# A change to a kernel

A Trainium2 kernel in raw Bass. Each change is traced through the code before it is run; then its result is given, and at the end why.

## The inputs

From the reference program:

~~~python
D_MODEL = 1024
BATCH = 1
SEQ = 256
DEPTH = 2
GRID_W = 64
CTX_LEN = 256
EPS = 1e-6
M_HEADS = 4
M_DH = D_MODEL // M_HEADS
M_WIDTH = M_HEADS * M_DH
M_CHUNK = 128
A_HEADS = 8
A_DH = D_MODEL // (2 * A_HEADS)
A_WIDTH = A_HEADS * 2 * A_DH
Q_BLOCK = 128
ROPE_BASE = 10000.0
H_WIDTH = D_MODEL
H_EMB = 33
H_FFN = 64
H_DECAY_MIN_PCT = 0.3
H_DECAY_MAX_PCT = 1.5
SHORT_CONV = 3
N_EXPERTS = 32
N_GROUPS = 4
TOPK_GROUPS = 1
TOP_K = 2
D_EXPERT = 512
MOE_BLOCK = 128
IN_SPLITS = (M_WIDTH, M_WIDTH, M_WIDTH, M_WIDTH, 4 * M_HEADS,
             A_WIDTH, A_WIDTH, A_WIDTH,
             H_WIDTH, H_WIDTH, H_WIDTH,
             3 * D_MODEL)
D_IN = sum(IN_SPLITS)
kernel_name = 'hybrid_mlstm_diffattn_hyena_moe_dit'
~~~

The reference program's inputs, by name, type and shape:

~~~text
x: float32 [1, 256, 1024]
c: float32 [1, 1024]
ctx: float32 [1, 256, 1024]
c_ctx: float32 [1024]
mod_w: float32 [2, 1024, 6144]
mod_b: float32 [2, 6144]
norm1_g: float32 [2, 1024]
norm2_g: float32 [2, 1024]
w_in: float32 [2, 1024, 13328]
merge_b: float32 [2, 3072]
m_conv_w: float32 [2, 3, 2048]
m_conv_b: float32 [2, 2048]
m_gate_b: float32 [2, 16]
m_norm_g: float32 [2, 256]
a_qnorm_g: float32 [2, 64]
a_knorm_g: float32 [2, 64]
a_lambda: float32 [2, 4, 64]
a_subln_g: float32 [2, 128]
h_conv_w: float32 [2, 3, 3072]
h_conv_b: float32 [2, 3072]
h_ffn_w1: float32 [2, 33, 64]
h_ffn_b1: float32 [2, 64]
h_ffn_w2: float32 [2, 64, 64]
h_ffn_b2: float32 [2, 64]
h_ffn_w3: float32 [2, 64, 2048]
h_freq: float32 [2, 64]
h_decay: float32 [2, 2048]
h_bias: float32 [2, 1024]
w_br_m: float32 [2, 1024, 1024]
w_br_a: float32 [2, 1024, 1024]
w_br_h: float32 [2, 1024, 1024]
w_out: float32 [2, 1024, 1024]
router_w: float32 [1024, 32]
router_b: float32 [32]
e_w1: float32 [2, 32, 1024, 512]
e_w3: float32 [2, 32, 1024, 512]
e_w2: float32 [2, 32, 512, 1024]
~~~

## The kernel

This version passes the check below. Parts that the changes do not touch are left out, as marked.

~~~python
import math
from contextlib import ExitStack, contextmanager
import numpy as np
import concourse.bass as bass
from concourse import mybir
P = 128
D = 1024
KC = D // P
SEQ = 256
NTOK = 2 * SEQ
DEPTH = 2
EPS = 1e-6
M_HEADS, M_DH = 4, 256
A_HEADS, A_DH = 8, 64
N_EXP, N_GRP, D_EXP, TOP_K = 32, 4, 512, 2
# ... lines 16 to 33 left out
C_QG, C_KG, C_SUB, C_MN = 208, 209, 210, 211
# ... lines 35 to 48 left out
class Early:
# ... lines 50 to 52 left out
    def issue(self, sp, i, dst, src):
        sp.dma_start(dst, src).then_inc(self.sems[i], 16)
# ... lines 55 to 63 left out
class Transfers:
# ... lines 65 to 67 left out
    def issue(self, sp, i, dst, src):
        sp.dma_start(dst, src).then_inc(self.sems[i], 16)
# ... lines 70 to 72 left out
class Chain:
    def __init__(self, eng, sem, base=0):
        self.eng, self.sem, self.base, self.n = eng, sem, base, 0
    def then(self, ins):
# ... lines 77 to 109 left out
def split_accumulate(pe, out, lhs, rhs, n, before=None):
# ... lines 111 to 144 left out
    t0, ns = spans(l)
# ... lines 146 to 181 left out
    for dst, src in filter_consts(K, 0)[2:4]:
        K.first.issue(act, 9, dst, src)
def load_first(sp, K):
    for dst, src in filter_consts(K, 0)[:2]:
        K.first.issue(sp, 12, dst, src)
    K.first.issue(sp, 5, K.X[:, :, :], K.A["xT"])
    for dst, src in filter_consts(K, 0)[4:6]:
# ... lines 189 to 191 left out
    for dst, src in ((K.modb, K.A["d_modb"]), (K.ident, K.A["d_ident"])):
# ... lines 193 to 199 left out
    for dst, src in constants:
# ... lines 201 to 208 left out
def stage_norm_filter(nc, K, l):
# ... lines 210 to 213 left out
    with stage(nc, *names) as (consts_in, late_consts_in, ones_set, tanh_done, silu_done, modulated, rows_copied, mod_turned, mod_step, layer_done, sin_in, sin_done,
# ... lines 215 to 232 left out
        pieces = [(tt, n) for n in (2, 3, 0, 1) for tt in range(2)]
# ... lines 234 to 240 left out
        K.mix_ahead = following = Ahead(nc, f"hyena{l}")
# ... lines 242 to 261 left out
        def _(act):
            def square():
                for k in range(KC):
                    act.activation(K.H[:, k, :], K.X[:, k, :], ACT.Square).then_inc(x_squared, 1)
# ... lines 266 to 282 left out
            act.wait_ge(chain, delta_step)
# ... lines 284 to 298 left out
            act.activation(rstd, total, ACT.Ln, scale=1.0 / D, bias=K.eps).then_inc(rooted, 1)
            act.wait_ge(rooted, 1)
            act.activation(rstd, rstd, ACT.Exp, scale=-0.5).then_inc(rooted, 1)
# ... lines 302 to 343 left out
        def _(pe):
# ... lines 345 to 399 left out
            pe.wait_ge(rooted, 1)
# ... lines 401 to 419 left out
        def _(v):
            ch = Chain(v, chain)
            def magnitudes():
                v.scalar_tensor_tensor(out=delta, in0=delta, scalar=-1.0, in1=delta, op0=ALU.mult, op1=ALU.max).then_inc(chain, 1)
# ... lines 424 to 477 left out
            v.wait_ge(rooted, 2)
# ... lines 479 to 525 left out
def stage_hyena(nc, K, l):
    t0, ns = spans(l)
# ... lines 528 to 530 left out
    with stage(nc, *names) as (tile_in0, tile_in1, tile_used, projected, centred, convolved, z_ready, z_turned,
# ... lines 532 to 537 left out
        K.merge_ahead = ahead = Ahead(nc, f"merge{l}2")
# ... lines 539 to 708 left out
        def _(v):
# ... lines 710 to 719 left out
            def convolve(ch, u, s, j):
                src, dst = seqs(projection(j, s)), seqs((x0[s], x1, vv)[j])
# ... lines 722 to 726 left out
                v.scalar_tensor_tensor(out=dst[:, :, 0:SEQ - 1], in0=src[:, :, 1:],
                                       scalar=K.cols[:, l, bass.ds(u + (C_HCW + 48 + 8 * j), 1)],
                                       in1=dst[:, :, 0:SEQ - 1], op0=ALU.mult, op1=ALU.add).then_inc(convolved, 1)
# ... lines 730 to 801 left out
    t0, ns = spans(l)
# ... lines 803 to 811 left out
        K.mix_ahead = following = Ahead(nc, f"mix{l}{branch}")
# ... lines 813 to 1025 left out
def stage_out(nc, K, l):
    t0, ns = spans(l)
    nt = ns * SEQ
    with stage(nc, "tile_in0", "tile_in1", "projected", "added", "squared", "summed", "w_rounded", "w_split", "y_rounded",
# ... lines 1030 to 1050 left out
        def _(pe):
            pe.sem_inc(added, 4 * ns)
            for u in range(KC // 2):
# ... lines 1054 to 1056 left out
                for c in range(2):
                    pe.wait_ge(added, (u * 2 + c + 1) * ns)
# ... lines 1059 to 1062 left out
            for k in range(KC):
                pe.wait_ge(squared, k + 1)
                last = pe.matmul(K.ps[:, 4, t0:], K.ones, K.H[:, k, t0:], start=(k == 0), stop=(k == KC - 1))
            last.then_inc(summed, 1)
        @block.scalar
        def _(act):
# ... lines 1069 to 1082 left out
            for u in range(KC // 2):
                for c in range(2):
                    act.wait_ge(added, (u * 2 + c + 5) * ns)
                    act.activation(K.H[:, u * 2 + c, t0:], K.X[:, u * 2 + c, t0:], ACT.Square).then_inc(squared, 1)
                if u + 2 < KC // 2:
                    weights(u + 2)
            act.wait_ge(squared, KC)
        @block.vector
        def _(v):
# ... lines 1092 to 1103 left out
            def tile(u, s):
                for c in range(2):
                    v.wait_ge(projected, u * 2 + c + 1)
                    for q in range(2 - ns, 2):
                        x = K.X[:, bass.ds(u * 2 + c, 1), q * SEQ:q * SEQ + SEQ].rearrange("p a t -> p (a t)")
                        v.scalar_tensor_tensor(out=x, in0=K.ps[:, 2 * s + c, q * SEQ - t0:q * SEQ - t0 + SEQ],
                                               scalar=K.mod[:, bass.ds(u * 2 + (48 * l + G1 + c), 1), q:q + 1].rearrange("p a b -> p (a b)"),
                                               in1=x, op0=ALU.mult, op1=ALU.add).then_inc(added, 1)
# ... lines 1112 to 1115 left out
            v.wait_ge(added, ns * (KC + 4))
def stage_attention(nc, K, l):
    t0, ns = spans(l)
# ... lines 1119 to 1122 left out
    names = ("consts_in", "tile_in0", "tile_in1", "lam_step", "lam_sum", "q_projected", "k_projected", "v_projected",
             "squared", "v_copied", "summed", "rooted", "normed", "rotated", "roped", "scored", "maxed", "exped",
             "weighted", "turned", "copied", "mixed", "o_squared", "o_summed", "o_rooted", "unit_out", "chain", "acts",
             "root_logs", "o_logs", "w_rounded", "w_split", "vt_copied", "v_turned")
    with stage(nc, *names) as (consts_in, tile_in0, tile_in1, lam_step, lam_sum, q_projected, k_projected, v_projected,
                               squared, v_copied, summed, rooted, normed, rotated, roped, scored, maxed, exped,
                               weighted, turned, copied, mixed, o_squared, o_summed, o_rooted, unit_out, chain,
                               acts, root_logs, o_logs, w_rounded, w_split, vt_copied, v_turned), nc.Block() as block:
        tile_in = [tile_in0, tile_in1]
        raw = [K.ring(s).rearrange("p (j k c) -> p j k c", j=3, k=KC) for s in range(2)]
        K.merge_ahead = ahead = Ahead(nc, f"merge{l}1")
# ... lines 1134 to 1149 left out
        lam = K.f(146, 8)
        prod = K.f(147, 2)[0:A_DH, :]
# ... lines 1152 to 1157 stand in the diff
            sp.dma_start(rope, K.A["d_rope"]).then_inc(consts_in, 16)
            def load(u, s):
# ... lines 1160 to 1167 left out
        def _(pe):
# ... lines 1169 to 1189 left out
            def project(u, j, ks, done, ahead_of=None):
                if 0 in ks:
                    pe.wait_ge(w_split, u * 3 + (j + 2))
                last = products(j, starts[j], ks, ahead_of)
# ... lines 1194 to 1202 stand in the diff
                pe.wait_ge(normed, u * 2 + 2)
                pe.wait_ge(o_rooted, u)
# ... lines 1205 to 1233 left out
            def step(u, s, first=False, more=True):
# ... lines 1235 to 1239 left out
                    o_sums(u - 1)
                v(0, 1, 2, 3)
# ... lines 1242 to 1248 stand in the diff
                        gate_products(pe, K, l, 1, ahead, 0, range(4 * n, 4 * n + 4))
                    if n == nq - 1:
                        for piece in pieces[nq:]:
# ... lines 1252 to 1275 left out
        def _(act):
# ... lines 1277 to 1294 left out
            def square(u, j):
                act.wait_ge((q_projected, k_projected)[j], u + 1)
                act.activation(sq[j][:, starts[j]:], K.ps[:, j, starts[j]:], ACT.Square).then_inc(squared, 1)
# ... lines 1298 to 1313 left out
            def o_root(u):
                act.wait_ge(o_summed, u + 1)
                act.wait_ge(unit_out, u)
                act.activation(ors[:, t0:], K.ps[:, 3, t0:], ACT.Ln, scale=1.0 / P, bias=K.eps).then_inc(o_logs, 1)
# ... lines 1318 to 1328 stand in the diff
                if more:
                    copy_v(u + 1)
# ... lines 1331 to 1335 left out
                for n in range(1, nq):
                    exps(u, n)
                    copy(u, n - 1)
                    if n == 1 and more:
                        values(u + 1, 1 - s)
# ... lines 1341 to 1350 stand in the diff
                    weights(u + 2, s, 1, q_projected)
                    weights(u + 2, s, 2, k_projected)
            for j in range(3):
# ... lines 1354 to 1361 stand in the diff
            step(0, 0, first=True)
            with act.Fori(0, KC // 2 - 2) as i:
# ... lines 1364 to 1366 left out
            step(KC - 2, 0, then=False)
# ... lines 1368 to 1370 left out
        def _(v):
# ... lines 1372 to 1391 left out
            def weights(u, s, j):
                v.wait_ge(w_rounded, u * 3 + (j + 1))
# ... lines 1394 to 1401 stand in the diff
                v.wait_ge(rotated, u + 1)
                for j in range(2):
                    lat = qk[j][s][:, SEQ:]
                    ch.then(v.tensor_tensor(tmp[j], K.ps[:, 3, j * SEQ:j * SEQ + SEQ], rope[:, 1, :], ALU.mult))
                    ch.then(v.tensor_tensor(lat, lat, rope[:, 0, :], ALU.mult))
# ... lines 1407 to 1412 left out
                for n, (q0, keys) in enumerate(qtiles):
                    v.wait_ge(scored, u * nq + n + 1)
                    ch.then(v.tensor_reduce(st[:, n, 2, :], K.ps[:, 4:6, 0:keys], AX.X, ALU.max))
# ... lines 1416 to 1420 left out
                    ch.then(v.reciprocal(st[:, n, 3, :], st[:, n, 1, :]))
                    ch.wait()
                    ch.then(v.tensor_tensor(st[:, n, 3, 1:2], st[:, n, 3, 1:2], lam[:, 3:4], ALU.mult))
# ... lines 1424 to 1427 left out
                    ch.then(v.tensor_scalar(w[n % 2][:, 0:keys], pr[n % 2][:, 0, 0:keys], st[:, n, 3, 0:1], None, ALU.mult))
# ... lines 1429 to 1431 left out
                    if n == 1 and then:
                        weights(u + 2, s, 0)
                if then:
# ... lines 1435 to 1442 left out
            unit(KC - 2, 0, then=False)
            unit(KC - 1, 1, then=False, last=True)
# ... lines 1445 to 1448 left out
def stage_mlstm(nc, K, l):
    t0, ns = spans(l)
# ... lines 1451 to 1457 left out
    with stage(nc, *names) as (raw_in0, raw_in1, w_rounded, w_split, qk_projected, centred, tapped, tanhed, qk_ready, v_projected,
# ... lines 1459 to 1475 left out
        K.merge_ahead = ahead = Ahead(nc, f"merge{l}0")
# ... lines 1477 to 1485 left out
        LAST = M_HEADS - 1
# ... lines 1487 to 1514 left out
        def _(pe):
# ... lines 1516 to 1574 left out
            def mix(h):
                for n, (t, d) in enumerate(outs):
# ... lines 1577 to 1580 left out
                    src = sources(t, d)
                    bank = K.ps[:, 4 + n % 4, 0:257]
                    accumulate(pe, bank, lambda i: W[d][:, src[i], t * P:t * P + P], lambda i: V[:, src[i], :],
                               len(src)).then_inc(summed, 1)
            def turn(h):
                pe.wait_ge(scaled, h * NT + NT)
                pe.wait_ge(tapped, min(h + 2, LAST) * 4 + 2)
# ... lines 1588 to 1609 left out
            pe.wait_ge(o_tanhed, 2 * LAST + 1)
            gate_products(pe, K, l, 0, ahead, 0, range(KC))
            turn(M_HEADS - 1)
            pe.wait_ge(unit_out, 2 * LAST)
            gate_products(pe, K, l, 0, ahead, 1, range(KC))
        @block.scalar
        def _(act):
# ... lines 1617 to 1686 left out
            def root(h):
                act.preload_act_table_set(LN_EXP)
                for i, t in enumerate(tiles):
                    act.wait_ge(normed, h * NO + 2 * i + 2)
                    act.wait_ge(squared, h * NT + i)
                    act.activation(junk, K.hs[:, t, h, :], ACT.Square, accum_out=sums[:, h, i:i + 1]).then_inc(squared, 1)
                act.wait_ge(squared, h * NT + NT)
                act.activation(sums[:, h, :], sums[:, h, :], ACT.Ln, scale=1.0 / M_DH, bias=K.eps).then_inc(root_step, 1)
                act.wait_ge(root_step, h + 1)
                act.activation(sums[:, h, :], sums[:, h, :], ACT.Exp, scale=-0.5).then_inc(rooted, 1)
# ... lines 1697 to 1707 left out
            for h in range(LAST):
                prepare(h + 1)
                act.wait_ge(summed, h * NO + NO)
# ... lines 1711 to 1724 left out
        def _(v):
# ... lines 1726 to 1763 left out
            def prepare(h, which):
                for j in which:
# ... lines 1766 to 1769 left out
                    src = K.ps[:, j, first[j]:].rearrange("p (s t) -> p s t", s=n)
                    dst = qk[j][:, j % 2, first[j]:].rearrange("p (s t) -> p s t", s=n)
# ... lines 1772 to 1776 left out
                    v.scalar_tensor_tensor(out=dst[:, :, 0:SEQ - 1], in0=src[:, :, 1:], scalar=tap(2),
                                           in1=dst[:, :, 0:SEQ - 1], op0=ALU.mult, op1=ALU.add).then_inc(tapped, 1)
# ... lines 1779 to 1783 left out
            def scale(h):
                v.wait_ge(rooted, h + 1)
# ... lines 1786 to 1834 left out
            def outputs(h):
                for n in range(0, NO, 4):
# ... lines 1837 to 1840 left out
                    v.wait_ge(summed, h * NO + n + 4)
# ... lines 1842 to 1865 left out
            for h in range(LAST):
# ... lines 1867 to 1872 left out
            gate(LAST)
            emit(M_HEADS - 2)
            split_ahead(v, K, 0, ahead, 0)
            outputs(LAST)
            scale(LAST)
            emit(LAST)
# ... lines 1879 to 1888 left out
def expert_tiles(K, l, e, s):
    up = lambda kib: K.f(kib, KC * D_EXP).rearrange("p (k f) -> p k f", k=KC)
    down = lambda kib: K.f(kib, 4 * D).rearrange("p (f d) -> p f d", f=4)
    places = (up(104 + 48 * s), up(120 + 48 * s), down(136 + 48 * s))
    return [(dst, K.A[w][l, bass.ds(e, 1)].rearrange("a p (k f) -> p (a k) f", k=k))
            for dst, w, k in zip(places, ("e_w1", "e_w3", "e_w2"), (KC, KC, 4))]
def stage_moe(nc, K, l):
    t0, ns = spans(l)
# ... lines 1897 to 1905 left out
    names = ("rooted", "scaled", "normed", "v_normed", "h_split", "slots_ready", "rows_made", "rows_copied", "diags", "w_ready", "pt_ready", "y_rounded", "y_split", "consts_in", "logits", "logits_copied", "logits_turned", "exped", "routed", "counted", "h_turned",
             "h_copied", "onehot", "gathered", "sorted_", "starts_turned", "starts_ready",
# ... lines 1908 to 1920 stand in the diff
        w2_in = [w2_in0, w2_in1]
        w1, w3, w2 = ([expert_tiles(K, l, 0, s)[i][0] for s in range(2)] for i in range(3))
# ... lines 1923 to 1944 left out
        def block_of(blocks, q):
            return next(m for m, b in enumerate(blocks + group) if b[0] + (len(blocks) - sum(x[2] for x in blocks) if m >= len(blocks) else 0) == q)
        def last_of(blocks, q):
            return max(m for m, b in enumerate(blocks) if b[0] == q)
        def load_up(sp, e, s, i):
            sp.dma_start(*expert_tiles(K, l, e, s)[i]).then_inc(up_in[s][i], 16)
        def load_down(sp, e, s):
            sp.dma_start(*expert_tiles(K, l, e, s)[2]).then_inc(w2_in[s], 16)
# ... lines 1953 to 1978 left out
        with nc.Block() as block:
# ... lines 1980 to 2094 left out
            def _(act):
                act.activation(rstd, total, ACT.Ln, scale=1.0 / D, bias=K.eps).then_inc(rooted, 1)
                act.wait_ge(rooted, 1)
                act.activation(rstd, rstd, ACT.Exp, scale=-0.5).then_inc(rooted, 1)
# ... lines 2099 to 2127 left out
            def _(v):
# ... lines 2129 to 2132 left out
                v.wait_ge(rooted, 2)
# ... lines 2134 to 2281 left out
                else:
                    do(v.tensor_copy(ints[:, START:START + 32], start[0:1, :]))
                    for i, j in enumerate((1, 4)):
# ... lines 2285 to 2291 left out
                do(v.tensor_scalar(steps, steps, cumb[:, N_EXP - 1:N_EXP], float(OVER_STEP), ALU.is_lt, ALU.mult))
# ... lines 2293 to 2295 left out
                for j, o in enumerate((first, second)):
# ... lines 2297 to 2311 left out
        if direct:
# ... lines 2313 to 2319 left out
            d_dest, w_hi, w_lo = ([tiled(K.r(kib + j, nt)) for j in range(2)] for kib in (76, 78, 80))
            w_raw = [tiled(K.f(82 + j, nt)) for j in range(2)]
            raised = lambda i: K.ps[:, i, 0:HF]
# ... lines 2323 to 2329 stand in the diff
                def _(sp):
                    def refill(k, s, freed=None):
                        for i, sem in enumerate((half_up, up, down_done)):
                            sp.wait_ge(sem, k + 1)
                            if freed is not None:
# ... lines 2335 to 2340 stand in the diff
                        refill(k, k)
                    with sp.Fori(0, (FIRST - 2 - OPEN) // 2) as i:
                        for s in range(2):
                            refill(i * 2 + (s + OPEN), s)
                    n = number(sp)
                    for sem in (half_up, up, down_done):
                        sp.wait_ge(sem, FIRST - 1)
                    for sem in (o_half, o_up, o_down):
                        sp.sem_inc(sem, 1)
                    with sp.Fori(0, over_steps) as i:
                        with sp.If(n > i * OVER_STEP):
                            for b in (i * OVER_STEP + j for j in range(OVER_STEP)):
                                e = sp.value_load(ints[0:1, bass.ds(b + OVER_E, 1)], min_val=0, max_val=N_EXP - 1)
                                for (dst, src), used, landed in zip(expert_tiles(K, l, e, 0), (o_half, o_up, o_down), (o_in1, o_in3, o_in2)):
                                    sp.wait_ge(used, b + 1)
# ... lines 2356 to 2363 stand in the diff
                    sp.wait_ge(result_out, KC // 2 * 16)
                @block.tensor
                def _(pe):
# ... lines 2367 to 2372 left out
                        return last
                    def turn(s):
# ... lines 2375 to 2382 stand in the diff
                        return last
                    def combine(s, begin=False, end=False):
                        for m in range(4):
                            for n, y in enumerate((y_hi[s], y_lo[s])):
# ... lines 2387 to 2391 left out
                    def row(r):
# ... lines 2393 to 2396 left out
                        for n, part in enumerate(parts):
                            last = pe.matmul(row_bank(r), K.ones_r, part.rearrange("p t n -> p (t n)"), start=(n == 0), stop=(n == len(parts) - 1))
                        last.then_inc(rows_made, 1)
                    def expert(k, s, first=False):
                        pe.wait_ge(taken, k + 1)
                        for i in range(2):
                            pe.wait_ge(up_in[s][i], (k - s) * 8 + 16)
                            raise_one(s, i).then_inc((half_up, up)[i], 1)
                            if first:
                                for r in (2 * i, 2 * i + 1):
                                    row(r)
                        if first:
                            pe.wait_ge(rows_copied, 4)
                        else:
                            pe.wait_ge(y_split, k)
                            combine(1 - s, begin=isinstance(k, int) and k == 1).then_inc(combined, 1)
                        pe.wait_ge(gated, k + 1)
                        turn(s).then_inc(g_turned, 1)
                        pe.wait_ge(g_copied, k + 1)
                        pe.wait_ge(w2_in[s], (k - s) * 8 + 16)
                        lower_one(s).then_inc(down_done, 1)
                    def finish(k, s, end=False):
                        pe.wait_ge(y_split, k + 1)
                        combine(s, end=end).then_inc(combined, 1)
                    for k in range(OPEN):
                        expert(k, k, first=k == 0)
                    with pe.Fori(0, (FIRST - OPEN) // 2) as i:
                        for s in range(2):
                            expert(i * 2 + (s + OPEN), s)
                    finish(FIRST - 1, 1)
                    n = number(pe)
                    with pe.Fori(0, over_steps) as i:
                        with pe.If(n > i * OVER_STEP):
                            for b in (i * OVER_STEP + j for j in range(OVER_STEP)):
# ... lines 2431 to 2437 left out
                                pe.wait_ge(o_copied, b + 1)
                                pe.wait_ge(o_in2, b * 16 + 16)
# ... lines 2440 to 2446 stand in the diff
                            pe.wait_ge(up_in[s][i], (k - s) * 8 + 16)
                            raise_one(s, i).then_inc((half_up, up)[i], 1)
                        if m:
                            finish(k - 1, 1 - s)
# ... lines 2451 to 2458 stand in the diff
                    act.preload_act_table(ACT.Exp)
                    def expert(k, s, first=False):
                        act.wait_ge(half_up, k + 1)
                        act.activation(th[s], raised(0), ACT.Tanh, scale=0.5).then_inc(tanh_done, 1)
                        if first:
                            for r in range(4):
                                act.wait_ge(rows_made, r + 1)
                                act.activation(rows[:, r, :], row_bank(r), ACT.Copy).then_inc(rows_copied, 1)
                        act.wait_ge(g_turned, k + 1)
                        act.activation(gT[s], raised(0).rearrange("p (j h t) -> p j h t", j=2, h=2), ACT.Copy).then_inc(g_copied, 1)
                        act.wait_ge(down_done, k + 1)
                        act.wait_ge(pt_ready, k + 1)
                        if first or (isinstance(k, int) and k == 1):
                            pass
                        else:
                            act.wait_ge(combined, k - 1)
                        act.activation(y_hi[s], lowered, ACT.Copy, scale=w_slot[s]).then_inc(y_rounded, 1)
                    for k in range(OPEN):
                        expert(k, k, first=k == 0)
                    with act.Fori(0, (FIRST - OPEN) // 2) as i:
                        for s in range(2):
                            expert(i * 2 + (s + OPEN), s)
                    n = number(act)
                    act.wait_ge(combined, FIRST)
                    with act.Fori(0, over_steps) as i:
                        with act.If(n > i * OVER_STEP):
                            for b in (i * OVER_STEP + j for j in range(OVER_STEP)):
# ... lines 2486 to 2490 left out
                                act.wait_ge(o_down, b + 2)
                                act.wait_ge(o_placed, b + 1)
# ... lines 2493 to 2499 stand in the diff
                    def take(k, s):
                        r = v.value_load(ints[0:1, bass.ds(k + START, 1)], min_val=0, max_val=A)
# ... lines 2502 to 2521 left out
                    def place(k, s):
                        slot = slot_at[:, bass.ds(k, 1)]
                        if not (isinstance(k, int) and k < 2):
                            v.wait_ge(combined, k - 1)
# ... lines 2526 to 2528 left out
                        if not (isinstance(k, int) and k == 0):
# ... lines 2530 to 2537 left out
                    def expert(k, s, then=True, alone=False):
                        if not alone:
                            split(k - 1, 1 - s)
                        v.wait_ge(tanh_done, k + 1)
                        v.scalar_tensor_tensor(out=part, in0=th[s], scalar=1.0, in1=raised(0), op0=ALU.add,
                                               op1=ALU.mult).then_inc(gate_step, 1)
                        place(k, s)
                        v.wait_ge(up, k + 1)
                        v.wait_ge(gate_step, k + 1)
                        v.scalar_tensor_tensor(out=g, in0=part, scalar=0.5, in1=raised(1), op0=ALU.mult,
                                               op1=ALU.mult).then_inc(gated, 1)
                        if then:
                            take(k + 2, s)
                        v.wait_ge(g_turned, k + 1)
# ... lines 2552 to 2554 left out
                    for k in range(OPEN):
                        expert(k, k, alone=k == 0)
                    with v.Fori(0, (FIRST - 2 - OPEN) // 2) as i:
                        for s in range(2):
                            expert(i * 2 + (s + OPEN), s)
                    for k in range(FIRST - 2, FIRST):
                        expert(k, k % 2, then=False)
                    split(FIRST - 1, 1)
                    v.wait_ge(combined, FIRST)
                    n = number(v)
                    v.sem_inc(o_step, 1)
                    v.sem_inc(o_combined, 1)
                    with v.Fori(0, over_steps) as i:
                        with v.If(n > i * OVER_STEP):
                            for b in (i * OVER_STEP + j for j in range(OVER_STEP)):
# ... lines 2570 to 2573 left out
                                v.wait_ge(o_combined, b + 1)
                                weigh(0, slot).then_inc(o_placed, 1)
# ... lines 2576 to 2582 left out
                                v.wait_ge(o_placed, b + 1)
                                v.wait_ge(o_rounded, b + 1)
                                mark(0, slot).then_inc(o_stored, 1)
                                v.wait_ge(o_stored, b + 1)
                                v.scalar_tensor_tensor(out=y_lo[0], in0=lowered, scalar=w_slot[0], in1=y_hi[0].bitcast(F32),
                                                       op0=ALU.mult, op1=ALU.subtract).then_inc(o_split, 1)
# ... lines 2589 to 2596 stand in the diff
                        v.scalar_tensor_tensor(out=K.X[:, d, SEQ:], in0=total_of(d), scalar=K.mod[:, 48 * l + G2 + d, 1:2],
                                               in1=K.X[:, d, SEQ:], op0=ALU.mult, op1=ALU.add).then_inc(added, 1)
                    v.wait_ge(added, KC)
# ... lines 2600 to 2606 left out
        with nc.Block() as block:
            number = lambda eng: eng.value_load(ints[0:1, OVER_N:OVER_N + 1], min_val=0, max_val=n_over)
            @block.sync
            def _(sp):
                def refill(p, s, k, block, freed=None):
                    e = sp.value_load(ints[0:1, bass.ds(block + EXPERT, 1)], min_val=0, max_val=N_EXP - 1) if EXTRAS else p + 2
                    for i, sem in enumerate((half_up, up, down_done)):
                        sp.wait_ge(sem, k + 1)
                        if freed is not None:
                            sp.wait_ge((o_half, o_up, o_down)[i], freed)
                        if i < 2:
                            load_up(sp, e, s, i)
                        else:
                            load_down(sp, e, s)
                if ns == 2:
                    load_down(sp, 1, 1)
                def refills(blocks, p, k, qs):
                    for q in qs:
                        refill(q + p, q % 2, last_of(blocks, q) + k, block_of(blocks, q + 2) + k)
# ... lines 2626 to 2630 left out
                for sem in (half_up, up, down_done):
# ... lines 2632 to 2634 left out
                with sp.Fori(0, over_steps) as i:
                    with sp.If(n > i * OVER_STEP):
                        for b in (i * OVER_STEP + j for j in range(OVER_STEP)):
                            e = sp.value_load(ints[0:1, bass.ds(b + OVER_E, 1)], min_val=0, max_val=N_EXP - 1)
                            for (dst, src), used, landed in zip(expert_tiles(K, l, e, 0), (o_half, o_up, o_down), (o_in1, o_in3, o_in2)):
                                sp.wait_ge(used, b + 1)
                                sp.dma_start(dst, src).then_inc(landed, 16)
                refill(N_EXP - 6, 0, FIRST_BLOCKS - 2, FIRST_BLOCKS, n + 1)
                refill(N_EXP - 5, 1, FIRST_BLOCKS - 1, FIRST_BLOCKS + 1)
                for m in range(2):
                    refill(N_EXP - 4 + m, m, FIRST_BLOCKS + m, FIRST_BLOCKS + m + 2)
            @block.tensor
            def _(pe):
# ... lines 2648 to 2663 left out
                def expert(k, s, p=None, first=False, rows=False, after_extra=False):
                    pe.wait_ge(taken, k + (1 if p is not None else 2))
                    for i in range(2):
                        if p is not None:
                            pe.wait_ge(up_in[s][i], (p - s) * 8 + 16)
                        raise_half(pe, s, i, range(KC)).then_inc((half_up, up)[i], 1)
                        if rows:
                            pe.wait_ge(y_out, k)
                            for r in (2 * i, 2 * i + 1):
                                row(r)
                    if rows:
                        pe.wait_ge(rows_copied, 4)
                    if not first:
                        back(k - 1, s if p is None else 1 - s, after_extra)
                    pe.wait_ge(gated, k + 1)
                    turn_gated(pe, s).then_inc(g_turned, 1)
                    pe.wait_ge(g_copied, k + 1)
                    if p is not None:
                        pe.wait_ge(w2_in[s], (p - s) * 8 + 16)
                    lower(pe, s).then_inc(down_done, 1)
# ... lines 2684 to 2717 left out
            def _(act):
                act.preload_act_table(ACT.Exp)
                def expert(e, s, with_rows=False):
                    act.wait_ge(half_up, e + 1)
                    act.activation(th[s], K.ps[:, 4 * s, 0:HF], ACT.Tanh, scale=0.5).then_inc(tanh_done, 1)
                    if with_rows:
                        for r in range(4):
                            act.wait_ge(rows_made, r + 1)
                            act.activation(rows[:, r, :], K.ps[:, (2, 6, 2, 6)[r], 0:nt], ACT.Copy).then_inc(rows_copied, 1)
                    act.wait_ge(g_turned, e + 1)
                    act.activation(gT[s], gated_turned(s), ACT.Copy).then_inc(g_copied, 1)
                    act.wait_ge(down_done, e + 1)
                    act.activation(y[s], K.ps[:, 4 * s + 2, :], ACT.Copy).then_inc(y_out, 1)
# ... lines 2731 to 2752 left out
            def _(v):
# ... lines 2754 to 2784 left out
                def expert(e, s, then=None, before=None, beside=()):
                    v.wait_ge(tanh_done, e + 1)
                    v.scalar_tensor_tensor(out=part, in0=th[s], scalar=1.0, in1=K.ps[:, 4 * s, 0:HF], op0=ALU.add,
                                           op1=ALU.mult).then_inc(gate_step, 1)
                    if beside:
                        weigh(beside)
                    v.wait_ge(up, e + 1)
                    v.wait_ge(gate_step, e + 1)
                    v.scalar_tensor_tensor(out=g, in0=part, scalar=0.5, in1=K.ps[:, 4 * s + 1, 0:HF], op0=ALU.mult,
                                           op1=ALU.mult).then_inc(gated, 1)
                    if before is not None:
                        store(e - 1, before)
                    if then is not None:
                        take(then, s)
                    v.wait_ge(g_turned, e + 1)
# ... lines 2800 to 2850 left out
        with nc.Block() as block:
# ... lines 2852 to 2860 left out
            def _(v):
                def place(c):
                    v.tensor_scalar(pt[:, c, :], rows[:, 0, :], slot_of[:, c:c + 1], None, ALU.is_equal).then_inc(combine_step, 1)
                    v.wait_ge(combine_step, c + 1)
# ... lines 2865 to 2873 left out
                for d in range(KC):
                    v.wait_ge(combined, d + 1)
                    for q in range(2 - ns, 2):
                        v.scalar_tensor_tensor(out=K.X[:, d, q * SEQ:q * SEQ + SEQ], in0=K.ps[:, 2 + d % banks, q * SEQ - t0:q * SEQ - t0 + SEQ],
                                               scalar=K.mod[:, 48 * l + G2 + d, q:q + 1], in1=K.X[:, d, q * SEQ:q * SEQ + SEQ],
                                               op0=ALU.mult, op1=ALU.add).then_inc(added, 1)
                v.wait_ge(added, KC * ns)
            @block.tensor
            def _(pe):
                def turn(c):
                    for hf in range(2):
# ... lines 2885 to 2889 left out
                        last.then_inc(y_turned, 1)
                def products(c, d):
# ... lines 2892 to 2894 left out
                    if c == SC - 1:
                        last.then_inc(combined, 1)
# ... lines 2897 to 2904 left out
                for d in range(banks, KC):
                    pe.wait_ge(added, (d - banks + 1) * ns)
# ... lines 2907 to 2909 left out
            def _(act):
                for n in range(2 * SC):
                    act.wait_ge(y_turned, n + 1)
# ... lines 2913 to 2916 left out
    K = Core(A)
# ... lines 2918 to 2931 left out
        K.f, K.r = place, rounded_at
        K.i = lambda kib, n: place(kib, n).bitcast(I32)
        K.ring = lambda s, n=3072: place(64 + 12 * s, n)
        chunked = lambda kib: K.f(kib, KC * NTOK).rearrange("p (k t) -> p k t", k=KC)
        K.X, K.H, K.Y, K.YB = chunked(0), chunked(16), chunked(32), chunked(48)
        K.dft = K.f(172, 4 * 2 * SEQ).rearrange("p (c t n) -> p c t n", c=4, t=2)
        K.spec = K.f(180, 2 * 2 * D).rearrange("p (c f n) -> p c f n", c=2, f=2)
        K.neg_m = K.f(132, 8 * NTOK).rearrange("p (r t) -> p r t", r=8)
        K.gate_cols = K.f(148, 2 * 4 * 36).rearrange("p (j t r) -> p j t r", j=2, t=4)
        K.masks = K.f(150, 2 * 2 * SEQ).rearrange("p (d b t) -> p d b t", d=2, b=2)
        K.hs = K.f(154, 4 * D).rearrange("p (t h c) -> p t h c", t=4, h=M_HEADS)
        K.og = K.YB
        K.Hhi, K.Hlo = (K.r(kib, KC * NTOK).rearrange("p (k t) -> p k t", k=KC) for kib in (16, 88))
# ... lines 2945 to 2949 left out
        before = sb("before", [P, P]); K.before = before[:, :]
# ... lines 2951 to 2963 left out
        K.ps = ps[:, :, :]
        K.early = Early(nc, 4)
        K.first = Transfers(nc, "first_in", 13)
# ... lines 2967 to 3045 left out
        for row, src in ((0, 0), (32, 8), (64, 4), (96, 12)):
# ... lines 3047 to 3089 left out
~~~

## The check

Each version is built for the chip and then run in the instruction-level simulator with its race detector on. The run must end, and the outputs must be finite and agree with the reference within bounds. A version can fail by a data race, a semaphore race, a deadlock, NaN or inf, wrong values, a read of memory that it has not written, or a refusal by the build. The simulator fills memory that was never written with NaN and refuses most reads of bytes that still belong to an earlier tile.

## Change 1, to the kernel above

~~~diff
--- before.py
+++ after.py
@@ -1152,6 +1152,7 @@
         gsub = K.f(148, 1)
         widths = (nt, NTOK)
         starts = (t0, 0)
+        sides = (0, 1) if ns == 2 else (1, 0)
         CHAIN = 4 * nq + 4
         @block.sync
         def _(sp):
@@ -1194,9 +1195,9 @@
                 if KC - 1 in ks:
                     last.then_inc(done, 1)
             def sums(u):
-                for j in range(2):
-                    pe.wait_ge(squared, u * 2 + (j + 1))
-                    if j == 0:
+                for n, j in enumerate(sides):
+                    pe.wait_ge(squared, u * 2 + (n + 1))
+                    if n == 0:
                         pe.wait_ge(exped, u * nq)
                     pe.matmul(K.ps[:, 4 + j, starts[j]:], K.group64, sq[j][:, starts[j]:], start=True, stop=True).then_inc(summed, 1)
             def rotate(u, s):
@@ -1242,7 +1243,9 @@
                 rotate(u, s)
                 v(4, 5, 6, 7)
                 score(u, s, 0)
-                pieces = [lambda: q(0, 1, 2, 3), lambda: q(4, 5, 6, 7), lambda: k(0, 1, 2, 3), lambda: k(4, 5, 6, 7)]
+                first_side, second_side = (q, k) if ns == 2 else (k, q)
+                pieces = [lambda: first_side(0, 1, 2, 3), lambda: first_side(4, 5, 6, 7),
+                          lambda: second_side(0, 1, 2, 3), lambda: second_side(4, 5, 6, 7)]
                 for n in range(nq):
                     pieces[n]()
                     if not more and n < 2:
@@ -1318,11 +1321,11 @@
                 act.wait_ge(o_logs, u + 1)
                 act.activation(ors[:, t0:], ors[:, t0:], ACT.Exp, scale=-0.5).then_inc(o_rooted, 1)
             def step(u, s, first=False, more=True, then=True):
-                for j in range(2):
-                    act.wait_ge(summed, u * 2 + j + 1)
+                for n, j in enumerate(sides):
+                    act.wait_ge(summed, u * 2 + n + 1)
                     t = slice(starts[j], NTOK)
                     act.activation(rs[j][:, t], K.ps[:, 4 + j, t], ACT.Ln, scale=1.0 / A_DH, bias=K.eps).then_inc(root_logs, 1)
-                    act.wait_ge(root_logs, u * 2 + (j + 1))
+                    act.wait_ge(root_logs, u * 2 + (n + 1))
                     act.activation(rs[j][:, t], rs[j][:, t], ACT.Exp, scale=-0.5).then_inc(rooted, 1)
                 if not first:
                     o_root(u - 1)
@@ -1341,10 +1344,10 @@
                         if then:
                             weights(u + 2, s, 0, v_projected)
                 if more:
-                    square(u + 1, 0)
+                    square(u + 1, sides[0])
                 copy(u, nq - 1)
                 if more:
-                    square(u + 1, 1)
+                    square(u + 1, sides[1])
                 act.wait_ge(mixed, u + 1)
                 act.activation(osq[:, t0:], K.ps[:, 7, t0:], ACT.Square).then_inc(o_squared, 1)
                 if more and then:
@@ -1354,8 +1357,8 @@
                 weights(0, 0, j, None)
             copy_v(0)
             weights(1, 1, 0, v_projected)
-            square(0, 0)
-            square(0, 1)
+            square(0, sides[0])
+            square(0, sides[1])
             weights(1, 1, 1, q_projected)
             weights(1, 1, 2, k_projected)
             values(0, 0)
@@ -1394,8 +1397,9 @@
                 remainder(v, W[j][1], raw[s][:, j], W[j][0]).then_inc(w_split, 1)
             def unit(u, s, first=False, then=True, last=False):
                 ch = Chain(v, chain, u * CHAIN)
-                for j, g in enumerate((C_QG, C_KG)):
-                    v.wait_ge(rooted, u * 2 + j + 1)
+                for n, j in enumerate(sides):
+                    g = (C_QG, C_KG)[j]
+                    v.wait_ge(rooted, u * 2 + n + 1)
                     t = slice(starts[j], NTOK)
                     v.scalar_tensor_tensor(out=qk[j][s][:, t], in0=K.ps[:, j, t], scalar=K.cols[:, l, g:g + 1],
                                            in1=rs[j][:, t], op0=ALU.mult, op1=ALU.mult).then_inc(normed, 1)
@@ -1908,13 +1912,13 @@
              "o_in1", "o_in3", "o_in2", "o_taken", "o_half", "o_up", "o_tanh", "o_step", "o_gated", "o_turned", "o_copied", "o_down", "o_out", "o_back", "o_stored",
              "up_in0", "up_in1", "up_in2", "up_in3", "w2_in0", "w2_in1",
              "taken", "half_up", "up", "tanh_done", "gate_step", "gated", "g_turned", "g_copied", "down_done", "y_out", "y_back", "stored",
-             "y_turned", "combined", "added", "combine_step", "chain", "o_placed", "o_rounded", "o_split", "o_combined", "result_out")
+             "y_turned", "combined", "added", "combine_step", "chain", "o_placed", "o_rounded", "o_split", "o_combined", "result_out", "w2_rest")
     with stage(nc, *names) as (rooted, scaled, normed, v_normed, h_split, slots_ready, rows_made, rows_copied, diags, w_ready, pt_ready, y_rounded, y_split, consts_in, logits, logits_copied, logits_turned, exped, routed, counted, h_turned,
                                h_copied, onehot, gathered, sorted_, starts_turned, starts_ready,
                                o_in1, o_in3, o_in2, o_taken, o_half, o_up, o_tanh, o_step, o_gated, o_turned, o_copied, o_down, o_out, o_back, o_stored,
                                up_in0, up_in1, up_in2, up_in3, w2_in0, w2_in1,
                                taken, half_up, up, tanh_done, gate_step, gated, g_turned, g_copied, down_done, y_out, y_back, stored,
-                               y_turned, combined, added, combine_step, chain, o_placed, o_rounded, o_split, o_combined, result_out):
+                               y_turned, combined, added, combine_step, chain, o_placed, o_rounded, o_split, o_combined, result_out, w2_rest):
         direct = ns == 1
         slot_at, over_at, place_of = (K.f(88 + 0.25 * i, n) for i, n in enumerate((N_EXP, 16, 1)))
         up_in = [[up_in0, up_in1], [up_in2, up_in3]]
@@ -2323,7 +2327,8 @@
             lowered = K.ps[:, 2, :]
             total_of = lambda j: K.ps[:, 4 + j // 2, j % 2 * SEQ:j % 2 * SEQ + SEQ]
             row_bank = lambda r: K.ps[:, 2 + r % 2, 0:nt]
-            FIRST, OPEN = N_EXP - 4, 2
+            LAST, OPEN = 8, 2
+            FIRST = N_EXP - LAST
             with nc.Block() as block:
                 number = lambda eng: eng.value_load(ints[0:1, OVER_N:OVER_N + 1], min_val=0, max_val=n_over)
                 @block.sync
@@ -2335,6 +2340,10 @@
                                 sp.wait_ge((o_half, o_up, o_down)[i], freed)
                             if i < 2:
                                 load_up(sp, k + 2, s, i)
+                            elif isinstance(k, int) and k + 2 == N_EXP - 1:
+                                dst, src = expert_tiles(K, l, k + 2, s)[2]
+                                for f, landed in ((0, w2_in[s]), (2, w2_rest)):
+                                    sp.dma_start(dst[:, f:f + 2, :], src[:, f:f + 2, :]).then_inc(landed, 16)
                             else:
                                 load_down(sp, k + 2, s)
                     for k in range(OPEN):
@@ -2356,8 +2365,8 @@
                                     sp.dma_start(dst, src).then_inc(landed, 16)
                     refill(FIRST - 2, 0, n + 1)
                     refill(FIRST - 1, 1)
-                    for m in range(2):
-                        refill(FIRST + m, m)
+                    for m in range(LAST - 2):
+                        refill(FIRST + m, m % 2)
                     for j in range(KC // 2):
                         sp.wait_ge(added, 2 * j + 2)
                         sp.dma_start(K.A["outT"][:, 2 * j:2 * j + 2, :], K.X[:, 2 * j:2 * j + 2, SEQ:]).then_inc(result_out, 16)
@@ -2375,8 +2384,8 @@
                         for j in range(2):
                             last = pe.transpose(raised(0)[:, j * P:j * P + P], g[:, j * P:j * P + P], K.ident)
                         return last
-                    def lower_one(s):
-                        for f in range(4):
+                    def lower_one(s, fs=range(4)):
+                        for f in fs:
                             for h in range(2):
                                 last = pe.matmul(lowered[h * S:h * S + S, :], gT[s][:, f % 2, f // 2, :], w2[s][:, f, h * 512:h * 512 + 512],
                                                  start=(f == 0), stop=(f == 3))
@@ -2440,7 +2449,7 @@
                                 lower_one(0).then_inc(o_down, 1)
                                 pe.wait_ge(o_split, b + 1)
                                 combine(0).then_inc(o_combined, 1)
-                    for m in range(4):
+                    for m in range(LAST):
                         k, s = FIRST + m, m % 2
                         pe.wait_ge(taken, k + 1)
                         for i in range(2):
@@ -2451,8 +2460,14 @@
                         pe.wait_ge(gated, k + 1)
                         turn(s).then_inc(g_turned, 1)
                         pe.wait_ge(g_copied, k + 1)
-                        pe.wait_ge(w2_in[s], (k - s) * 8 + 16)
-                        lower_one(s).then_inc(down_done, 1)
+                        if k == N_EXP - 1:
+                            pe.wait_ge(w2_in[s], (k - s) * 8 + 16)
+                            lower_one(s, (0, 1))
+                            pe.wait_ge(w2_rest, 16)
+                            lower_one(s, (2, 3)).then_inc(down_done, 1)
+                        else:
+                            pe.wait_ge(w2_in[s], (k - s) * 8 + 16)
+                            lower_one(s).then_inc(down_done, 1)
                     finish(N_EXP - 1, 1, end=True)
                 @block.scalar
                 def _(act):
@@ -2493,7 +2508,7 @@
                                 act.wait_ge(o_combined, b + 1)
                                 act.activation(y_hi[0], lowered, ACT.Copy, scale=w_slot[0]).then_inc(o_rounded, 1)
                     act.wait_ge(o_combined, n + 1)
-                    for m in range(4):
+                    for m in range(LAST):
                         expert(FIRST + m, m % 2)
                 @block.vector
                 def _(v):
@@ -2589,8 +2604,8 @@
                     for m in range(2):
                         take(FIRST + m, m)
                     v.wait_ge(o_combined, n + 1)
-                    for m in range(4):
-                        expert(FIRST + m, m % 2, then=m < 2, alone=m == 0)
+                    for m in range(LAST):
+                        expert(FIRST + m, m % 2, then=m < LAST - 2, alone=m == 0)
                     split(N_EXP - 1, 1)
                     v.wait_ge(combined, N_EXP)
                     for d in range(KC):
~~~

### Trace

1. Hunks in order.
 - Attention constants: `sides` is (0, 1) for `ns == 2`, (1, 0) for `ns == 1`.
 - PE `sums`: banks 4 and 5 are filled in `sides` order; waits go by position `n`.
 - PE `step`: the four projection pieces run k before q when `ns == 1`.
 - ACT `step`: `rs[j]` is made in `sides` order; semaphores `summed`, `root_logs`, `rooted`.
 - ACT squares, steady and opening: `sides` order; `squared`, `sq[j]`.
 - DVE `unit`: the norm products run in `sides` order; `rooted`, `normed`.
 - MoE names: `w2_rest` is appended to the names and to the `as` tuple.
 - MoE direct branch: `LAST = 8`, so `FIRST` goes from 28 to 24.
 - SP `refill`: the w2 load of expert 31 is split into two DMAs, on `w2_in[s]` and `w2_rest`.
 - SP tail: six refills instead of two.
 - `lower_one` takes `fs`; the PE, ACT and DVE tails run 8 experts; PE's last expert lowers in two halves.

2. Does every counted wait in the attention swap still name the side it guards? Take `ns == 1`, u = 0. ACT runs `square(0, 1)`, waiting `k_projected` 1, then `square(0, 0)`, so `squared` is 1 after k and 2 after q. PE `sums(0)`: n=0, j=1 waits `squared` 1 and reads `sq[1]` into bank 5; n=1, j=0 waits 2 and reads `sq[0]` into bank 4. `summed` 1 means k, 2 means q. ACT n=0 waits `summed` 1, reads bank 5, waits `root_logs` 1, and its Exp raises `rooted` to 1. DVE n=0, j=1 waits `rooted` 1 and reads bank 1 and `rs[1]`, with `g` taken as `(C_QG, C_KG)[1]`. At u = 3 the waits are 7 and 8 in the same order. Every position agrees.

3. Is bank 5 free when `sums(u)` writes it first? The wait `exped, u * nq` stands under `n == 0`, ahead of whichever bank comes first. It asks for all exps of the units before u, and the DVE reduction over `K.ps[:, 4:6, ...]` precedes those through the softmax chain. The lines that attach `exped` are left out, but the count covers every tile of the earlier units. While PE then fills bank 4, ACT may read bank 5: different banks, which the Trainium skill's PSUM page allows.

4. Can the k-first projection overwrite bank 1 too early? `rotate(u, s)` comes before the pieces and waits `normed, u * 2 + 2`, both sides' products, so banks 0 and 1 have both been read by then. The squares of unit u come earlier still, as `rooted` depends on them. `rotate` waits for the full pair, so the order inside the pair does not matter to it.

5. Could the swap make a cycle through the weights? For k of unit u+1, `project` waits `w_split` (u+1)*3+3, and q then waits (u+1)*3+2, already met. That k split is fed by ACT's `weights(u+1, ..., 2, k_projected)` at the tail of step u-1, which needs only PE work of step u-1 and is issued before ACT's step u. PE reaches these pieces in step u. With `nq` = 2, the first side ends at `pieces[1]`; ACT's `square(u + 1, sides[0])`, now k, waits on that. The second side is issued under `n == nq - 1`, and ACT's second square follows `copy(u, nq - 1)`. Each square still pairs with the piece in its old place. ACT's tail weights wait for q and k, both projected in that step. No cycle appears. `q` and `k` are read as values before the loop now; their definitions are left out, but the same step used both names.

6. `sq[j]` and `rs[j]` reuse: ACT's square for u+1 follows its own waits on `summed` u*2+2, so PE has read both `sq`. `rs` of unit u follows `summed` of unit u, which follows PE's wait on `normed` of u-1. Closed for both orders.

7. Expert indices with `FIRST` = 24.
 - PE: k = 0, 1, then 11 trips: 2 to 23, then `finish(23, 1)`, overflow, tail 24 to 31.
 - ACT: the same ranges.
 - DVE: 0, 1, then 10 trips: 2 to 21, then 22 and 23 with `then=False`. Loop takes reach 23; `take(FIRST + m, m)` gives 24 and 25; the tail's `m < 6` takes 26 to 31.
 - SP: refills 0, 1, then 2 to 21, loading up to expert 23; then 22 (after overflow), 23, and `FIRST + m` = 24 to 29, loading 24 to 31.
 Each expert appears once, and even ones fall in slot 0 because 24 is even.

8. Does overflow still borrow slot 0 safely? SP waits `half_up`, `up` and `down_done` at 23, that is, expert 22 done in slot 0. Expert 24 then goes in by `refill(22, 0, n + 1)`, with `o_half`, `o_up`, `o_down` at n+1: one opening `sem_inc` plus n uses. Expert 23 sits in slot 1. The borrowing is shut on both ends.

9. Do the tail's counts of `combined` meet? Before overflow there are 23 from `expert` plus one from `finish(23)`: 24, which ACT and DVE await as `FIRST`. Tail m = 1 to 7 runs `finish(24..30)`, giving 25 to 31, and the last gives 32 = `N_EXP`. At m = 2, k = 26, `place` waits `combined` 25, given at PE's m = 1 after `y_split` 25; DVE does `split(24)` in `expert(25)`. So PE's m = 1 is fed before DVE's m = 2. At m = 7, k = 31 waits 30, given at m = 6. `alone=m == 0` skips `split(23)`, already done. `end=True` stays only on the last finish.

10. Is a tail raise safe for more than four trips? PE waits `taken` k+1; DVE issues `take(k + 2, s)` after issuing `gated` of k, whose `up` wait follows the raises. Bank 0 of the raises is read again by ACT into `gT`, and PE has waited `g_copied` of the previous expert before going on. Bank 1 is read by the `gated` product, also awaited. For `lowered`, bank 2, `finish(k-1)` waits `y_split` k first. The body of `take` is left out; integer k was already used there.

11. Is the split load right? It fires only at k = 29, m = 5, s = 1: `m % 2` is 1. The test is short-circuited for loop values. `dst` and `src` are both [p, 4, 1024]; slices 0:2 and 2:4 cover them. SP has waited `down_done` 30, so expert 29 has finished reading slot 1. `w2_in[1]` gets 16 from each of the 16 odd experts: 256, and PE's wait is 30*8+16 = 256. The second half has its own semaphore, so no completion can stand in for the other; the Trainium skill's DMA page warns against two transfers in flight sharing one.

12. PE at k = 31: `lower_one(s, (0, 1))` starts at f = 0; after `w2_rest` 16, f = 2, 3 accumulate and stop. `fs` indexes both `gT` and `w2` correctly. The output halves are 64 partitions each, hence different quadrants, so each start clears its own region, and nothing else writes bank 2 between. `down_done` sits on the last matmul only. `w2_rest` makes about 71 names in the stage, and it takes the same last place in both lists.

13. Weighing. No count disagrees and no access lost its order. The riskiest new access is PE's read of `w2[1]` chunks 2 and 3, closed by `pe.wait_ge(w2_rest, 16)`; next is the early write of bank 1, closed by `pe.wait_ge(normed, u * 2 + 2)`. The unseen bodies of `take` and of the `q`/`k` helpers leave a small doubt. The forecast is that this version passes.

Verdict before the run: it passes the check (chance of passing: 89 in 100).

### Result

The version passed the check.

## Why change 1 passed

A near version failed with a semaphore race:

~~~text
SemaphoreRace: PE (I-20969) waits for semaphore $193 w2_in1_0 >= 256, which can be met by SP (I-19863) (incremented it to 256) and also by SP (I-19864) (incremented it to 272): on hardware the wait may pass after either.
~~~

From that version to this one:

~~~diff
--- before.py
+++ after.py
@@ -1913,5 +1913,5 @@
              "up_in0", "up_in1", "up_in2", "up_in3", "w2_in0", "w2_in1",
              "taken", "half_up", "up", "tanh_done", "gate_step", "gated", "g_turned", "g_copied", "down_done", "y_out", "y_back", "stored",
-             "y_turned", "combined", "added", "combine_step", "chain", "o_placed", "o_rounded", "o_split", "o_combined", "result_out")
+             "y_turned", "combined", "added", "combine_step", "chain", "o_placed", "o_rounded", "o_split", "o_combined", "result_out", "w2_rest")
     with stage(nc, *names) as (rooted, scaled, normed, v_normed, h_split, slots_ready, rows_made, rows_copied, diags, w_ready, pt_ready, y_rounded, y_split, consts_in, logits, logits_copied, logits_turned, exped, routed, counted, h_turned,
                                h_copied, onehot, gathered, sorted_, starts_turned, starts_ready,
@@ -1919,5 +1919,5 @@
                                up_in0, up_in1, up_in2, up_in3, w2_in0, w2_in1,
                                taken, half_up, up, tanh_done, gate_step, gated, g_turned, g_copied, down_done, y_out, y_back, stored,
-                               y_turned, combined, added, combine_step, chain, o_placed, o_rounded, o_split, o_combined, result_out):
+                               y_turned, combined, added, combine_step, chain, o_placed, o_rounded, o_split, o_combined, result_out, w2_rest):
         direct = ns == 1
         slot_at, over_at, place_of = (K.f(88 + 0.25 * i, n) for i, n in enumerate((N_EXP, 16, 1)))
@@ -2343,6 +2343,6 @@
                             elif isinstance(k, int) and k + 2 == N_EXP - 1:
                                 dst, src = expert_tiles(K, l, k + 2, s)[2]
-                                for f in (0, 2):
-                                    sp.dma_start(dst[:, f:f + 2, :], src[:, f:f + 2, :]).then_inc(w2_in[s], 16)
+                                for f, landed in ((0, w2_in[s]), (2, w2_rest)):
+                                    sp.dma_start(dst[:, f:f + 2, :], src[:, f:f + 2, :]).then_inc(landed, 16)
                             else:
                                 load_down(sp, k + 2, s)
@@ -2464,5 +2464,5 @@
                             pe.wait_ge(w2_in[s], (k - s) * 8 + 16)
                             lower_one(s, (0, 1))
-                            pe.wait_ge(w2_in[s], (k - s) * 8 + 32)
+                            pe.wait_ge(w2_rest, 16)
                             lower_one(s, (2, 3)).then_inc(down_done, 1)
                         else:
~~~

The place most easily broken is the split load of the last expert's down weights. At k = 29, s = 1, SP issues two DMAs back to back, one for chunks 0:2 and one for chunks 2:4, and PE starts on the first half before the second is awaited.

The line that keeps it right is `for f, landed in ((0, w2_in[s]), (2, w2_rest)):`. Sixteen odd experts each add 16 to `w2_in[1]`, so only the first half of expert 31 brings it to 256, which `pe.wait_ge(w2_in[s], (k - s) * 8 + 16)` asks for. The second half is awaited alone by `pe.wait_ge(w2_rest, 16)`.

In the near version both halves incremented `w2_in[s]`. The message names PE's wait for `w2_in1_0 >= 256`, which SP's I-19863 (to 256) and I-19864 (to 272) can both meet. These are evidently the two halves, since the differing lines are the split and its second wait.

The rule is in the message, and the DMA page supports it: engines finish independently, so two transfers in flight on one semaphore can fill a count before the first has fully landed. PE could then read unlanded weights on a chip (not run).

The trace in hindsight. The forecast was right. Step 11 decided it: "The second half has its own semaphore, so no completion can stand in for the other", with 16 × 16 = 256 and 30*8+16 = 256, both correct; the near version's message confirms it. Step 12 correctly follows the second wait.

Step 12's "about 71 names" is true: the printed tuple holds 71 with `w2_rest`.

Steps 2 and 5 rest partly on left-out bodies (`q`, `k`, `weights`), step 3 on the unprinted lines that attach `exped`, step 10 on `take`. The pass settles those doubts for the simulator only.

To carry over. When one DMA is split into two that are consumed separately, check that each half increments its own semaphore, so that each wait's count can be reached only by the half it guards, or that the second half's increment is ordered after the wait for the first half or after the increments that this wait counts.
